# A change to a kernel

A Trainium2 kernel in raw Bass. Each change is traced through the code before it is run; then its result is given, and at the end why.

## The inputs

From the reference program:

~~~python
D_MODEL = 1024
BATCH = 1
SEQ = 512
DEPTH = 4
DEC_BATCH = 8
DEC_SEQ = 8
PAST_LEN = 1024
PAGE_SIZE = 128
N_MIXERS = 3
N_GMLP_LAYERS = (DEPTH + 2) // 3
N_CONV_LAYERS = (DEPTH + 1) // 3
N_MLA_LAYERS = DEPTH // 3
ALPHA = (2.0 * DEPTH) ** 0.25
BETA = (8.0 * DEPTH) ** -0.25
LN_EPS = 1e-5
RMS_EPS = 1e-6
GMLP_DIM = 2 * D_MODEL
GMLP_GROUPS = 8
GMLP_CHUNK = 128
CONV_WIDTH = 31
MLA_HEADS = 8
MLA_Q_RANK = 384
MLA_KV_RANK = 256
MLA_NOPE = 128
MLA_ROPE = 64
MLA_V = 128
ROPE_THETA = 10000.0
Q_BLOCK = 128
MLA_SCALE = (MLA_NOPE + MLA_ROPE) ** -0.5
FFN_DIM = ((8 * D_MODEL + 3 * 256 - 1) // (3 * 256)) * 256
kernel_name = 'hybrid_gmlp_conformer_mla_adaln_deepnorm_step'
~~~

The reference program's inputs, by name, type and shape:

~~~text
x_prompt: float32 [1, 512, 1024]
x_sample: float32 [8, 8, 1024]
cache_ckv: float32 [1, 80, 128, 256]
cache_krope: float32 [1, 80, 128, 64]
state_conv: float32 [1, 8, 30, 1024]
page_table: int32 [8, 8]
c_prompt: float32 [1, 1024]
c_sample: float32 [8, 1024]
ada_w: float32 [4, 1024, 6144]
ada_b: float32 [4, 6144]
ln_mix_g: float32 [4, 1024]
ln_mix_b: float32 [4, 1024]
ln_ffn_g: float32 [4, 1024]
ln_ffn_b: float32 [4, 1024]
ffn_w_gate: float32 [4, 1024, 2816]
ffn_w_up: float32 [4, 1024, 2816]
ffn_w_down: float32 [4, 2816, 1024]
gmlp_w_in: float32 [2, 1024, 4096]
gmlp_ln_g: float32 [2, 2048]
gmlp_ln_b: float32 [2, 2048]
gmlp_w_s: float32 [2, 8, 128, 128]
gmlp_b_s: float32 [2, 8, 128]
gmlp_w_out: float32 [2, 2048, 1024]
conv_w_pw1: float32 [1, 1024, 2048]
conv_b_pw1: float32 [1, 2048]
conv_w_dw: float32 [1, 31, 1024]
conv_b_dw: float32 [1, 1024]
conv_ln_g: float32 [1, 1024]
conv_ln_b: float32 [1, 1024]
conv_w_pw2: float32 [1, 1024, 1024]
conv_b_pw2: float32 [1, 1024]
mla_w_down: float32 [1, 1024, 704]
mla_g_q: float32 [1, 384]
mla_g_kv: float32 [1, 256]
mla_w_uq: float32 [1, 384, 1536]
mla_w_uk: float32 [1, 256, 8, 128]
mla_w_uv: float32 [1, 256, 8, 128]
mla_w_o: float32 [1, 1024, 1024]
~~~

## The kernel

This version passes the check below. Parts that the changes do not touch are left out, as marked.

~~~python
from contextlib import ExitStack
import numpy as np
import concourse.bass as bass
from concourse import mybir
F32 = mybir.dt.float32
F32R = mybir.dt.float32r
I32 = mybir.dt.int32
ACT = mybir.ActivationFunctionType
ALU = mybir.AluOpType
AX = mybir.AxisListType
P = 128
D = 1024
KT = D // P
SEQ = 512
DEC_B, DEC_T = 8, 8
NS = DEC_B * DEC_T
TOK = SEQ + NS
HALF = TOK // 2
HP = SEQ - HALF
TT = 5
DEPTH = 4
NC = 1 + DEC_B
# ... lines 23 to 30 left out
HEADS, NOPE, ROPE, VD = 8, 128, 64, 128
QR, KVR = 384, 256
DOWN = QR + KVR + ROPE
PAGES, PAGE = 8, 128
PAST = PAGES * PAGE
R = HEADS * DEC_T
ALPHA = (2.0 * DEPTH) ** 0.25
LN_EPS, RMS_EPS = 1e-5, 1e-6
SCALE = (NOPE + ROPE) ** -0.5
NEG = -1e30
UNIT = 1024
SLOTS, BANKS = 5, 4
# ... lines 43 to 49 left out
    last = 4 + (l % 3 == 0)
    return {5: 3, 9: 4, 13: 4, 17: last}, 8 - last
def ada_behind(l, m):
    return ada_groups(l)[0].get(m, 0) if l < DEPTH else 0
def ada_used_by(l, m):
    return ADA_FIRST + sum(n for t, n in ada_groups(l)[0].items() if t <= m)
def ada_ring(l):
# ... lines 57 to 62 stand in the diff
FULL = SAMPLES + DEC_B * (CTX + DEC_T)
XW = SEQ + QT * (TG - 1)
class Tally:
    def __init__(self, start=0):
        self.n = start
    def up(self, k=1):
        self.n += k
        return self.n
# ... lines 71 to 81 left out
def trunk(nc, A, O):
    ctx = ExitStack()
    with ctx:
        def sem(name):
            return ctx.enter_context(nc.semaphore(name))
# ... lines 87 to 94 left out
        def sb(name, shape, dt=F32):
# ... lines 96 to 110 left out
        ident = sb("ident", [P, P])
# ... lines 112 to 124 left out
        pt_sb = sb("pt_sb", [1, DEC_B * PAGES], I32)
# ... lines 126 to 209 left out
        sp_ = at("sp_", [P, PAST + P], F32, qr_at)
        spT = at("spT", [P, PAGES + 1, P], F32, qr_at + size([P, PAST + P]))
        qas = sp3("qas", [P, 2, DEC_B, HEADS, DEC_T])
        mk = Place(kn_at, size([P, HEADS, SEQ]), "mla-kn")
        pgrT = mk("pgrT", [P, PAST])
        scx = mk("scx", [P, KVR])
# ... lines 216 to 222 left out
        smask = ml("smask", [P, DEC_B // 2, P])
        cmask = ml("cmask", [P, P])
        att = ml("att", [P, 4, 8])
        satt = ml("satt", [P, 8])
# ... lines 227 to 235 left out
        pgT = ms("pgT", [P, 2, 2, PAST])
        pgrs = [ms("pgr0", [P, PAGES, 2, ROPE])]
# ... lines 238 to 253 left out
        pgs = (pg_a, pg_b, pg_c)
# ... lines 255 to 263 left out
        pb = ctx.enter_context(nc.psum_tensor("pb", [P, 8, 512], F32))
        const_in = sem("const_in")
        const_made = sem("const_made")
        raw_full = [sem(f"raw_full{i}") for i in range(SLOTS)]
# ... lines 268 to 277 left out
        acc_ready = sem("acc_ready")
        acc_free = sem("acc_free")
        aux_ready = sem("aux_ready")
        aux_free = sem("aux_free")
# ... lines 282 to 339 left out
        nm_ready = sem("nm_ready")
        sc_free = sem("sc_free")
        p_ready = sem("p_ready")
        pt_ready = sem("pt_ready")
        pt_copied = sem("pt_copied")
        mask_in = sem("mask_in")
# ... lines 346 to 351 stand in the diff
        yt_ready = sem("yt_ready")
        yt_copied = sem("yt_copied")
        mv_ready = sem("mv_ready")
        sd_ready = sem("sd_ready")
        rs_ready = sem("rs_ready")
# ... lines 357 to 363 left out
        def per_row(t, e, m):
            r = t[:, e % RING_T, m, :]
            return r[:, 0:1], r[:, 1:NC].unsqueeze(2).to_broadcast([P, DEC_B, DEC_T])
        def bt(ap):
            return ap.rearrange("p (b t) -> p b t", b=DEC_B)
        def full_s(ap):
            return ap[:, SAMPLES:].rearrange("p (b t) -> p b t", b=DEC_B)
# ... lines 371 to 384 left out
        DCH = ((0, 256), (256, 256), (512, 192))
        class Plan:
# ... lines 387 to 394 left out
            def product(self, n, *done):
                self.products += n
                for u in done:
                    self.freed[u] = self.products
        plan = Plan()
# ... lines 400 to 403 left out
        def plan_down_norm(w, k0, kt, by_half=False):
# ... lines 405 to 435 left out
        def plan_conv(l):
            j = l // 3
            for m in range(KT):
# ... lines 439 to 445 left out
                else:
                    plan.product(3, us[0])
                    plan.product(1, us[1])
                plan.mark[l, m] = len(plan.srcs)
            plan_down_norm(A["conv_w_pw2"][j], 0, KT, by_half=True)
        def plan_mla(l):
            j = l // 3
            wd, wq = A["mla_w_down"][j], A["mla_w_uq"][j]
            for c, (c0, n) in enumerate(DCH):
                us = [plan.unit(wcols(wd, 4 * kh, 4 * kh + 4, c0, n)) for kh in range(2)]
                first_two(c, us)
            wr = wq.rearrange("(k p) (h n) -> k p h n", p=P, h=HEADS)
            for c in range(2):
                u = plan.unit(*[wr[k, :, 4 * c:4 * c + 4, NOPE:] for k in range(3)])
                plan.product(TT, u)
            for h in range(HEADS):
                u = plan.unit(wcols(wq, 0, 3, h * (NOPE + ROPE), NOPE))
                plan.product(2, u)
                if h:
                    plan.product(1)
            plan.product(1)
# ... lines 467 to 473 stand in the diff
            for n, (first, count) in enumerate(GU):
                for m in range(first, first + count):
                    if m == 1:
                        continue
                    us = [plan.unit(wcols(w, 0, KT, (m + e) * P, P)) for e in range(2 if m == 0 else 1) for w in (wg, wu)]
                    if m == 0:
                        plan.product(4)
                        for u in us:
                            plan.product(1, u)
                        m = 1
                    else:
                        plan.product(3, us[0])
                        plan.product(1, us[1])
                    plan.mark[l, "m", m] = len(plan.srcs)
                if n < 2:
                    plan_down_all(wd, first, count)
                    plan.mark[l, "d", n] = len(plan.srcs)
            plan_down_norm(wd, GU[2][0], GU[2][1])
            plan.mark[l, "end"] = len(plan.srcs)
        plan.product(2 * TT)
        for l in range(DEPTH):
            (plan_gmlp, plan_conv, plan_mla)[l % 3](l)
            plan.mark[l, "mix"] = len(plan.srcs)
            plan_ffn(l)
        N_UNITS = len(plan.srcs)
        landed = []
# ... lines 500 to 506 stand in the diff
        tail_banks = {}
        def tail_rows(tt):
            return P if tt < TT - 1 else NS
        def first_order(n_blocks):
# ... lines 511 to 517 left out
        ada_b = A["ada_b"].rearrange("l (m c) -> (l m) c", c=P)
        loads = [
            (ident[:], A["c_ident"]),
# ... lines 521 to 523 left out
        for n, name in enumerate(("ln_mix_g", "ln_mix_b", "ln_ffn_g", "ln_ffn_b")):
            loads.append((stage[32 * n:32 * n + 32, 2, :], A[name].rearrange("l (m c) -> (l m) c", c=P)))
        row = 0
# ... lines 527 to 531 left out
        def _(sp):
            for dst, src in loads[0::2]:
                sp.dma_start(dst, src).then_inc(const_in, 16)
            U = Tally()
            def load_to(end):
                while U.n < end:
                    u = U.n
                    s = u % SLOTS
                    if u >= SLOTS:
                        sp.wait_ge(acc_ready, plan.freed[u - SLOTS])
                    at_ = 0
                    for src in plan.srcs[u]:
                        words = src.shape[1] * src.shape[2]
                        sp.dma_start(w_raw[:, s, at_:at_ + words].rearrange("p (k n) -> p k n", k=src.shape[1]), src
                                     ).then_inc(raw_full[s], 16)
                        at_ += words
                    U.up()
            AP = Tally(KT)
            def ada_to(l, end):
                while AP.n < ADA_PAIRS * l + min(ada_ring(l) if l else ADA_PAIRS, end):
                    p = AP.n - ADA_PAIRS * l
                    g, k = divmod(p, KT)
                    if l == 0:
                        buf, full, _, free = ada_place(p)
# ... lines 556 to 560 left out
                    sp.dma_start(buf.unsqueeze(1), wcols(A["ada_w"][l], k, k + 1, g * 2048, 2048)).then_inc(full, 16)
# ... lines 562 to 572 left out
            def ffn(l):
# ... lines 574 to 584 left out
                else:
                    load_to(plan.mark[l, "mix"])
                    for n, name in enumerate(("ln_ffn_g", "ln_ffn_b")):
                        sp.dma_start(fgb[:, n], A[name][l].partition_broadcast(P)).then_inc(fgb_in, 16)
# ... lines 589 to 592 left out
            for l in range(DEPTH):
# ... lines 594 to 610 left out
                elif l % 3 == 1:
                    conv_in = plan.mark[l, KT - 1]
                    load_to(conv_in + 3)
                    sp.wait_ge(acc_ready, plan.freed[conv_in - 1])
                    ada_conv_to(l, 20)
                    load_to(conv_in + 5)
                    ada_conv_to(l, 24)
                    a_n.up(16)
                else:
                    load_to(plan.mark[l, "q"] - HEADS)
                    sp.wait_ge(d_ready, 1 + TT)
                    sp.dma_start(uv0[:], A["mla_w_uv"][j].rearrange("(c p) h v -> p c (h v)", p=P)
                                 ).then_inc(uv_full, 16)
                    sp.dma_start(cmask[:], A["c_causal"]).then_inc(mask_in, 16)
                    pairs = A["c_smask"].rearrange("r (p b) c -> b r p c", b=2)
                    for b in range(2):
                        sp.dma_start(smask[R * b:R * (b + 1)], pairs[b]).then_inc(mask_in, 16)
                    load_to(plan.mark[l, "q"])
                    sp.wait_ge(pt_in, 16)
                    sp.wait_ge(vt_free, 8)
                    for p in range(DEC_B // 2):
# ... lines 632 to 649 stand in the diff
                ffn(l)
                a_n.up(2 * FFN // P)
            def y_rows(tt, cols):
                dst = (O["y_prompt"][0, tt * P:(tt + 1) * P, cols] if tt < TT - 1
                       else O["y_sample"].rearrange("b t d -> (b t) d")[:, cols])
                sp.dma_start(dst, yt[0:tail_rows(tt), tt, cols]).then_inc(y_out, 16)
# ... lines 656 to 676 left out
        def _(pool):
# ... lines 678 to 695 left out
            def conv(l):
                for m in range(KT):
# ... lines 698 to 706 left out
                    nc.gpsimd.tensor_tensor(prods[m % 2][:], win, one(wdT, m).unsqueeze(1).unsqueeze(1)
                                            .to_broadcast([P, DEC_B, DEC_T, CW]), ALU.mult).then_inc(prod_ready, 1)
# ... lines 709 to 712 left out
                    if m == 3:
                        pool.wait_ge(xa_ready, 16 * (2 * l + 1))
                        xs = xa[:, :, SEQ:].rearrange("p m (b t) -> p m b t", b=DEC_B)
                        nc.gpsimd.tensor_tensor(xs, xs, gbw[:, :, 1:NC].unsqueeze(3)
                                                .to_broadcast([P, KT, DEC_B, DEC_T]), ALU.add).then_inc(bias_in, 1)
            for l in range(DEPTH):
                if l % 3 == 1:
                    conv(l)
                elif l % 3 == 2:
# ... lines 722 to 727 left out
                    pool.wait_ge(pg_used, 3)
# ... lines 729 to 737 left out
        def _(pe):
# ... lines 739 to 755 left out
            def mm(out, lhsT, rhs, start, stop):
                return nc.tensor.matmul(out, lhsT, rhs, start=start, stop=stop)
            def ada_pair(p, first, end, conv_bank=None):
# ... lines 759 to 765 left out
                if l == 0:
                    buf, full, count, _ = ada_place(pl)
# ... lines 768 to 797 left out
            def acc_bank():
                pe.wait_ge(acc_free, G.n + 1)
                return G.n % BANKS
            def aux_bank():
                pe.wait_ge(aux_free, X.n + 1)
                return BANKS + X.n % BANKS
            def product(out, ks, w_at, parts, w_moves=False):
                return part_product(out, ks, w_at, parts, True, True, w_moves)
# ... lines 806 to 838 left out
            def transposes(parts):
                b = aux_bank()
                for n, (c0, src) in enumerate(parts):
                    rows, cols = src.shape
                    last = nc.tensor.transpose(pb[0:cols, b, c0:c0 + rows], src, ident[0:rows, 0:rows])
                last.then_inc(aux_ready, 1)
                X.up()
# ... lines 846 to 869 left out
            def two_banks(t, h):
                banks = []
# ... lines 872 to 1188 left out
            def mla(l):
# ... lines 1190 to 1223 left out
                for k in range(3):
                    for tt in range(TT):
                        rows = (ckv[:, tt, k * P:(k + 1) * P] if k < 2
# ... lines 1227 to 1237 left out
                def absorb(h):
# ... lines 1239 to 1243 left out
                    last.then_inc(acc_ready, 1)
# ... lines 1245 to 1264 left out
                pe.wait_ge(aux_free, X.n + BANKS)
# ... lines 1266 to 1269 left out
                pe.wait_ge(acc_free, G.n + BANKS)
# ... lines 1271 to 1273 left out
                pe.wait_ge(aux_free, X.n + BANKS)
# ... lines 1275 to 1293 left out
                def contexts(n):
                    qb, h = divmod(n, HEADS)
                    pe.wait_ge(pt_copied, n + 1)
                    pe.wait_ge(acc_free, G.n + BANKS - 1)
                    for kb in range(qb + 1):
                        last = mm(pb[:, n % 2, 0:P], vtok[:, kb, h * P:(h + 1) * P], pT[:, n % 2, kb, :],
                                  kb == 0, kb == qb)
                    last.then_inc(acc_ready, 1)
# ... lines 1302 to 1313 left out
                        scores(i + 2)
                    for n in (2 * i, 2 * i + 1):
                        contexts(n)
                pe.wait_ge(sc_free, NA)
                pe.wait_ge(pt_copied, NA)
# ... lines 1319 to 1349 stand in the diff
                                mm(pair_rows(b, n, k1 - k0), qas[:, c, 2 * p + n].rearrange("p h t -> p (h t)"), k,
                                   c == 0, False)
                        for n in range(2):
                            rows = slice(ROPE * n, ROPE * (n + 1))
# ... lines 1354 to 1364 stand in the diff
                    if p + 1 < PAIRS:
                        turn_pages(p + 1)
# ... lines 1367 to 1398 stand in the diff
                        G.up()
                AR.up(16)
                down_norm(KT, by_half=True, between=last_samples, early=early)
            for l in range(DEPTH):
                (gmlp, conv, mla)[l % 3](l)
                for n, (first, count) in enumerate(GU):
# ... lines 1405 to 1413 left out
        def _(act):
            fn = nc.scalar.activation
            G, Q, SV, VNA, KA, LA = Tally(), Tally(), Tally(), Tally(), Tally(), Tally()
            for dst, src in loads[1::2]:
                act.dma_start(dst, src).then_inc(const_in, 16)
            act.dma_start(x_in[:, 0:4, :], A["x_prompt"][0].rearrange("(t p) d -> p t d", p=P)).then_inc(x_full, 16)
            act.dma_start(x_in[0:NS, 4, :], A["x_sample"].rearrange("b t d -> (b t) d")).then_inc(x_full, 16)
            for p in range(KT):
                buf, loaded, _, _ = ada_place(p)
                act.dma_start(buf.unsqueeze(1), wcols(A["ada_w"][0], p, p + 1, 0, 2048)).then_inc(loaded, 16)
# ... lines 1424 to 1429 left out
            def square(m0, m1, h):
                act.wait_ge(y_ready, YR.up())
                fn(sq[:, m0:m1, half_cols(h)], xa[:, m0:m1, half_cols(h)], ACT.Square).then_inc(sq_ready, 1)
# ... lines 1433 to 1438 left out
            def deviation(t, h):
                b_mean, b_sq = stat_banks[t, h]
                act.wait_ge(mean_ready, MN.up())
                fn(sqt[:, h, :], pb[:, b_mean, 0:HALF], ACT.Square).then_inc(sq_ready, 1)
                act.wait_ge(var_ready, SV.up())
                fn(pb[:, b_sq, 0:HALF], pb[:, b_sq, 0:HALF], ACT.Sqrt, bias=epsl[:, 0:1]).then_inc(std_ready, 1)
            def apply(t, early, loads=None):
                for h in range(2):
# ... lines 1447 to 1451 left out
                    for g in range(2):
# ... lines 1453 to 1455 left out
                        for i in range(4):
# ... lines 1457 to 1459 left out
                            for dst in (hf[:, g, i, 0:w], h_hi[:, m, h * HALF:h * HALF + w]):
                                last = fn(dst, xa[:, m, h * HALF:h * HALF + w], ACT.Identity,
                                          scale=cs[:, t % RING_T, m, 0:1], bias=cb[:, t % RING_T, m, 0:1])
# ... lines 1463 to 1470 left out
            def residuals(t):
                act.wait_ge(h_ready, 4 * (t + 1))
                for h in range(2):
                    for m in range(KT):
                        fn(xa[:, m, half_cols(h)], xa[:, m, half_cols(h)], ACT.Identity,
                           scale=ag[:, t, m:m + 1], bias=ab[:, t, m:m + 1]).then_inc(xa_ready, 1)
            def final():
                def copy_out(n, tt, q):
                    rows = tail_rows(tt)
# ... lines 1480 to 1487 left out
                def standard(out, rows, tt, cols):
                    fn(out, yt[0:rows, tt, cols], ACT.Identity, scale=rs[0:rows, tt:tt + 1],
                       bias=nmr[0:rows, tt:tt + 1]).then_inc(xh_ready, 1)
# ... lines 1491 to 1498 left out
                for tt in range(2, TT):
                    rows = tail_rows(tt)
# ... lines 1501 to 1534 left out
            def gmlp(l):
# ... lines 1536 to 1549 left out
                def normalise_v(g):
# ... lines 1551 to 1555 left out
                    for tt in range(TT):
                        last = fn(vn[:, g % 2, tt, :], v_sb[:, tt, g * 256:(g + 1) * 256], ACT.Identity,
                                  scale=vrs[:, tt:tt + 1], bias=vnb[:, tt:tt + 1])
# ... lines 1559 to 1593 left out
            def conv(l):
# ... lines 1595 to 1600 left out
                def spread(m):
# ... lines 1602 to 1604 left out
                    for q in range(QT):
                        src = full[QC * q:QC * (q + 1), m % 3, 0:XW]
                        src = bass.AP(tensor=src.tensor, offset=src.offset, ap=[src.ap[0], [1, QT], [1, XW]])
                        dst = x4[:, m % 2, q]
# ... lines 1609 to 1625 left out
                for h in range(2):
                    for m in range(KT):
# ... lines 1628 to 1632 left out
                        for dst in (hf[:, g, i, :], a_hi[:, m, half_cols(h)]):
                            last = fn(dst, yc[:, m, half_cols(h)], ACT.Silu,
                                      scale=par[:, C_CG + m:C_CG + m + 1], bias=par[:, C_CB + m:C_CB + m + 1])
# ... lines 1636 to 1640 left out
            def mla_loads():
                act.dma_start(rtab[:], A["c_rope"]).then_inc(mla_in, 16)
                act.dma_start(gqk[:, 0:QR], A["mla_g_q"][0].partition_broadcast(P)).then_inc(mla_in, 16)
                act.dma_start(gqk[:, QR:], A["mla_g_kv"][0].partition_broadcast(P)).then_inc(mla_in, 16)
# ... lines 1645 to 1648 left out
            def mla(l):
# ... lines 1650 to 1652 left out
                def square_sums(n, width, c0, tts):
# ... lines 1654 to 1659 left out
                    fn(part_, part_, ACT.Sqrt, scale=1.0 / width, bias=epsl[:, 1:2]).then_inc(ssq_ready, 1)
                square_sums(0, QR, 0, range(TT))
                for q in range(4):
                    act.wait_ge(uk_ready, q + 1)
                    fn(ukT[:, 2 * q:2 * q + 2, :].rearrange("p h c -> p (h c)"),
                       pb[:, BANKS + (turn_at[0] + q) % BANKS, :], ACT.Copy).then_inc(aux_free, 1)
                square_sums(1, KVR, QR, range(4))
                square_sums(1, KVR, QR, range(4, TT))
                for k in range(3):
                    act.wait_ge(kt_ready, k + 1)
                    fn(ckvT[:, k, 0:SEQ] if k < 2 else krT[:, 0:SEQ], pb[:, k, :], ACT.Copy).then_inc(kt_copied, 1)
                fn(ckvT[:, :, SEQ:], pb[:, 3, 0:2 * P].rearrange("p (k t) -> p k t", k=2)[:, :, NS:], ACT.Copy
                   ).then_inc(kt_copied, 1)
                fn(krT[:, SEQ:], pb[:, 3, 2 * P + NS:3 * P], ACT.Copy).then_inc(kt_copied, 1)
# ... lines 1674 to 1682 left out
                for n in range(HEADS):
                    act.wait_ge(kvt_ready, n + 1)
                    fn(kn[:, n, :],
                       pb[:, BANKS + (expand_at[0] + n) % BANKS, :], ACT.Copy).then_inc(aux_free, 1)
                def values(tt, banks):
                    for q, b in enumerate(banks):
                        act.wait_ge(kvt_ready, HEADS + 2 * tt + q + 1)
                        fn(vtok[:, tt, q * 512:(q + 1) * 512], pb[:, b, :], ACT.Copy).then_inc(vt_free, 1)
# ... lines 1691 to 1693 left out
                def expo(n):
                    N = (n // HEADS + 1) * P
                    act.wait_ge(nm_ready, n + 1)
                    if n >= 4:
                        act.wait_ge(pt_ready, n - 3)
                    fn(pexp[:, n % 4, 0:N], pb[:, SCORE_BANKS[n % 4], 0:N], ACT.Exp, scale=SCALE,
                       bias=att[:, n % 4, 0:1], accum_out=att[:, n % 4, 1:2])
# ... lines 1701 to 1707 left out
                for n in range(NA):
                    N = (n // HEADS + 1) * P
                    act.wait_ge(pt_ready, n + 1)
                    if n >= 2:
                        act.wait_ge(acc_ready, G.n - 1)
                    fn(pT[:, n % 2, :, :].rearrange("p k q -> p (k q)")[:, 0:N], pb[:, 6 + n % 2, 0:N], ACT.Copy
                       ).then_inc(pt_copied, 1)
                    G.up()
# ... lines 1716 to 1734 stand in the diff
                G.up(4)
            firsts = (gmlp_first, conv_first, mla_first)
            apply(0, firsts[0])
            for l in range(DEPTH):
                (gmlp, conv, mla)[l % 3](l)
                apply(2 * l + 1, first_gates)
                for n, (first, count) in enumerate(GU):
# ... lines 1742 to 1751 left out
        def _(dve):
# ... lines 1753 to 1755 left out
            def aux():
                dve.wait_ge(aux_ready, XR.up())
                b = BANKS + X.n % BANKS
                X.up()
                return b
# ... lines 1761 to 1764 left out
            dve.sem_inc(acc_free, BANKS)
            dve.sem_inc(aux_free, BANKS)
            dve.sem_inc(a_ready, 8)
            for n in range(2):
                dve.sem_inc(vo_done[n], 16)
# ... lines 1770 to 1774 left out
            for c0, rows in ((C_ADA, P), (C_ADA + P, DEPTH * ADA_M - P), (C_LN, P), (C_PW1, C_END - C_PW1)):
                v.tensor_copy(par[:, c0:c0 + rows], pb[:, aux(), 0:rows]).then_inc(aux_free, 1)
            dve.drain().then_inc(coef_ready, 1)
            for tt in range(TT):
                n = P if tt < 4 else NS
                for q in range(2):
                    dve.wait_ge(acc_ready, G.n + 1)
                    v.tensor_copy(xa[:, 4 * q:4 * q + 4, tt * P:tt * P + n],
                                  pb[:, G.n % BANKS, :].rearrange("p (m t) -> p m t", m=4)[:, :, 0:n]
                                  ).then_inc(acc_free, 1)
# ... lines 1785 to 1787 left out
            def ln_rows(kind, l):
                c0 = C_LN + 32 * kind + KT * l
                return par[:, c0:c0 + KT]
            AC, PR = Tally(), Tally()
            def ada_copy():
                dve.wait_ge(ada_used, PR.n)
                v.tensor_copy(ada_row[:], pb[:, BANKS + X.n % BANKS, :]).then_inc(aux_free, 1)
                X.up()
                dve.drain().then_inc(ada_copied, 1)
            def ada_part():
                dve.wait_ge(ada_used, PR.n)
                v.tensor_copy(ada_row[:], pb[:, BANKS + X.n % BANKS, :]).then_inc(aux_free, 1)
                X.up()
            def ada_rest(l):
                dve.drain()
                dve.wait_ge(ada_used, PR.up(ada_groups(l)[1]))
                v.tensor_tensor(ada_row[:], ada_row[:], pb[:, BANKS + X.n % BANKS, :], ALU.add).then_inc(aux_free, 1)
                X.up()
                dve.drain().then_inc(ada_copied, 1)
            def ada_coefs(l, g):
                def add(dst, e):
# ... lines 1809 to 1813 left out
                def scaled(t):
                    n = t % 2
                    tr = t % RING_T
                    if t:
                        gain, bias = [ln_rows(2 * (1 - n) + e, l - 1 + n).unsqueeze(2).to_broadcast([P, KT, NC])
# ... lines 1819 to 1830 left out
                bk = aux()
# ... lines 1832 to 1852 left out
            def add_norm(e, m, h):
# ... lines 1854 to 1860 left out
                last_ = v.scalar_tensor_tensor(out=y, in0=ps[:, 0:w], scalar=gp, in1=y, op0=ALU.mult, op1=ALU.add)
                if h:
                    dve.drain()
                    ys = one(xa, m, slice(SEQ, TOK))
                    last_ = v.tensor_tensor(ys, ys, ps[:, HP:HALF], ALU.add)
# ... lines 1866 to 2185 left out
            def conv(l):
# ... lines 2187 to 2219 left out
                def taps(m, more):
# ... lines 2221 to 2226 left out
                    if m:
                        dve.wait_ge(ysq_ready, m)
                        for acc, y in ((s_sum, yc[:, m - 1, :]), (s_sq, sqy[:, (m - 1) % 2, :])):
                            last_ = v.tensor_tensor(acc[:], acc[:], y, ALU.add)
# ... lines 2231 to 2238 left out
                    for dst, n, c0 in ((st_p, CTX, 0), (st_s, NS, P)):
                        last_ = v.tensor_copy(dst[:, m * P:(m + 1) * P], pb[0:n, b, c0:c0 + P])
# ... lines 2241 to 2279 left out
            def down_tokens(c, tt):
                c0, n = DCH[c]
                dve.wait_ge(acc_ready, G.n + 1)
                if tt == TT - 1:
                    ps, dst = pb[:, G.n % BANKS, 0:n], dtok[:, tt, c0:c0 + n]
# ... lines 2285 to 2294 left out
            def mla(l):
                half = ROPE // 2
                sample_pairs(h_both_d)
                def scale_queries():
# ... lines 2299 to 2302 left out
                    for tt in range(TT):
                        last_ = v.scalar_tensor_tensor(out=dtok[:, tt, 0:QR], in0=dtok[:, tt, 0:QR],
# ... lines 2305 to 2377 left out
                def evac_q(h, hf_):
                    dve.wait_ge(acc_ready, G.n + 1)
                    v.tensor_copy(qn[:, h, half_cols(hf_)], pb[:, G.n % BANKS, 0:HALF]).then_inc(acc_free, 1)
                    G.up()
                def evac_absorbed(h):
                    dve.wait_ge(acc_ready, G.n + 1)
                    v.tensor_copy(qas[:, :, :, h, :], pb[:, G.n % BANKS, 0:2 * NS]
                                  .rearrange("p (c b t) -> p c b t", c=2, b=DEC_B)).then_inc(acc_free, 1)
# ... lines 2386 to 2397 left out
                for q in range(4):
                    v.tensor_copy(qrT[:, q, 0:SEQ], pb[:, aux(), :]).then_inc(aux_free, 1)
                    ps = pb[:, aux(), NS:P]
                    for n in range(2):
                        for hh in range(2):
                            last_ = v.tensor_copy(
                                qrs[ROPE * n:ROPE * (n + 1), :, 2 * q + hh, :],
                                ps[ROPE * hh:ROPE * (hh + 1)].rearrange("p (a b t) -> p b a t", b=2, t=DEC_T)[:, n])
                    last_.then_inc(aux_free, 1)
                dve.wait_ge(mask_in, 48)
                NA = 4 * HEADS
                def maxima(n):
# ... lines 2410 to 2417 left out
                    v.tensor_scalar(att[:, n % 4, 0:1], att[:, n % 4, 3:4], -SCALE, None, ALU.mult
                                    ).then_inc(nm_ready, 1)
                def scale_rows(n):
# ... lines 2421 to 2424 left out
                    v.tensor_scalar(pexp[:, n % 4, 0:N], pexp[:, n % 4, 0:N], att[:, n % 4, 2:3], None, ALU.mult
                                    ).then_inc(p_ready, 1)
                def evac_context(n):
                    qb, h = divmod(n, HEADS)
                    dve.wait_ge(acc_ready, G.n + 1)
                    v.tensor_copy(qn[:, h, qb * P:(qb + 1) * P], pb[:, n % 2, 0:P]).then_inc(acc_free, 1)
# ... lines 2431 to 2435 left out
                for i in range(NA // 2):
# ... lines 2437 to 2439 left out
                    if i:
                        for n in (2 * i - 2, 2 * i - 1):
                            evac_context(n)
                    if i + 2 < NA // 2:
                        for n in (2 * i + 4, 2 * i + 5):
# ... lines 2445 to 2495 stand in the diff
                          ).then_inc(acc_free, 1)
                    dve.drain().then_inc(a_ready, 8)
                    G.up()
                dve.wait_ge(kv_out, 64)
                down_norm(2 * l, ffn_first, by_half=True, between=sample_values)
            for t in range(1, 2 * DEPTH):
                l, n = divmod(t, 2)
                v.tensor_scalar(ag[:, t, :], ln_rows(2 * (1 - n), l - 1 + n), ALPHA, None, ALU.mult)
                v.tensor_scalar(ab[:, t, :], ln_rows(2 * (1 - n) + 1, l - 1 + n), ALPHA, None, ALU.mult)
# ... lines 2505 to 2539 left out
def constants():
# ... lines 2541 to 2543 left out
    row = np.arange(HEADS * DEC_T) % DEC_T
    col = np.arange(P) - NS
    smask = np.full((HEADS * DEC_T, DEC_B, P), NEG, f)
# ... lines 2547 to 2559 left out
def kernel(**inputs):
# ... lines 2561 to 2564 left out
    feeds, A, O = {}, {}, {}
    for name, a in arrays.items():
        feeds["in_" + name] = a
        A[name] = nc.dram_tensor("in_" + name, a.shape, mybir.dt.from_np(a.dtype), kind="ExternalInput").ap()
    for name, shape in OUTS_.items():
        O[name] = nc.dram_tensor("out_" + name, shape, F32, kind="ExternalOutput").ap()
# ... lines 2571 to 2573 left out
~~~

## The check

Each version is built for the chip and then run in the instruction-level simulator with its race detector on. The run must end, and the outputs must be finite and agree with the reference within bounds. A version can fail by a data race, a semaphore race, a deadlock, NaN or inf, wrong values, a read of memory that it has not written, or a refusal by the build. The simulator fills memory that was never written with NaN and refuses most reads of bytes that still belong to an earlier tile. The race detector takes semaphore waits and drains, with what follows from them, as order. Queue order serves between TensorE's matmuls and transposes, except in the row-tile case below; on another engine it does not order a compute instruction's write after an earlier compute instruction's read, whatever the distance. It also counts as data races, when nothing orders them, two engines on one PSUM bank and 32-partition quadrant, reads included; two matmuls from different row tiles of one tiling mode into one bank and quadrant; and two Pool instructions in which different Q7 cores both read or both write the same 16 partitions, the cores being counted from each operand's start partition. A wait on an engine's compute instruction covers its earlier compute instructions. Most reads of SBUF or PSUM bytes last written under another tensor's name are refused, padding included.

## Change 1, to the kernel above

~~~diff
--- before.py
+++ after.py
@@ -57,6 +57,9 @@
     return 16 if l % 3 == 1 else ADA_PAIRS
 RING_T = 4
 SCORE_BANKS = (4, 5, 2, 3)
+PAIRS = DEC_B // 2
+TURNS = 10
+ACT_TURNS = (0, 6, 7)
 C_ADA, C_LN, C_PW1, C_DW, C_CG, C_CB, C_PW2, C_C = 0, 192, 320, 336, 344, 352, 360, 368
 C_END = C_C + NC * KT
 SAMPLES = CTX + SEQ + 2
@@ -346,6 +349,17 @@
         pt_in = sem("pt_in")
         pg_full = [sem(f"pg_full{i}") for i in range(3)]
         pg_used = sem("pg_used")
+        pages_turned = sem("pages_turned")
+        turns_act = sem("turns_act")
+        turns_dve = sem("turns_dve")
+        ss_ready = sem("ss_ready")
+        sp_ready = sem("sp_ready")
+        sp_turned = sem("sp_turned")
+        spt_act = sem("spt_act")
+        spt_dve = sem("spt_dve")
+        ctx_ready = sem("ctx_ready")
+        ctx_turned = sem("ctx_turned")
+        ctxs_done = sem("ctxs_done")
         se_ready = sem("se_ready")
         uv_full = sem("uv_full")
         fgb_in = sem("fgb_in")
@@ -467,7 +481,7 @@
             plan.mark[l, "q"] = len(plan.srcs)
             plan.product(4 * HEADS)
             plan.mark[l, "contexts"] = plan.products
-            plan.product(5 * DEC_B + 1)
+            plan.product(1)
             plan_down_norm(A["mla_w_o"][j], 0, KT, by_half=True)
         def plan_ffn(l):
             wg, wu, wd = A["ffn_w_gate"][l], A["ffn_w_up"][l], A["ffn_w_down"][l]
@@ -500,7 +514,17 @@
         for u in range(N_UNITS):
             landed.append(16 * len(plan.srcs[u]) + (landed[u - SLOTS] if u >= SLOTS else 0))
         block = ctx.enter_context(nc.Block())
-        score_banks = {}
+        def turns_of(p, by_act):
+            return [TURNS * p + i for i in range(TURNS) if (i in ACT_TURNS) == by_act]
+        def turn_copied(n):
+            by_act = n % TURNS in ACT_TURNS
+            done = sum((i % TURNS in ACT_TURNS) == by_act for i in range(n + 1))
+            return (turns_act if by_act else turns_dve), done
+        def turn_dst(n):
+            i = n % TURNS
+            if i >= 8:
+                return pgrT[:, (i - 8) * 512:(i - 7) * 512]
+            return pgT[:, i // 4, i // 2 % 2, i % 2 * 512:(i % 2 + 1) * 512]
         expand_at = []
         turn_at = []
         stat_banks = {}
@@ -632,18 +656,19 @@
                         if p == 2:
                             sp.wait_ge(acc_ready, plan.mark[l, "contexts"])
                         if p >= 3:
-                            load_to(plan.mark[l, "q"] + SLOTS)
                             sp.wait_ge(pg_used, p - 2)
                         for b in range(2):
-                            for g in range(PAGES):
-                                n = (2 * p + b) * PAGES + g
-                                page = sp.value_load(pt_sb[0:1, n:n + 1], min_val=0,
-                                                     max_val=A["cache_ckv"].shape[1] - 1)
+                            n = (2 * p + b) * PAGES
+                            _, pages = nc.values_load_multi_w_load_instructions(
+                                pt_sb[0:1, n:n + PAGES], engines=[mybir.EngineType.SP], min_val=0,
+                                max_val=A["cache_ckv"].shape[1] - 1)
+                            for g, page in enumerate(pages):
                                 sp.dma_start(pgs[p % 3][:, b, g, :].unsqueeze(1), A["cache_ckv"][j, bass.ds(page, 1)]
                                              .rearrange("a p c -> p a c")).then_inc(pg_full[p % 3], 16)
                                 sp.dma_start(pgrs[p % 3][:, g, b, :].unsqueeze(1), A["cache_krope"][j, bass.ds(page, 1)]
                                              .rearrange("a p c -> p a c")).then_inc(pg_full[p % 3], 16)
-                    sp.wait_ge(nm_ready, 4 * HEADS + DEC_B // 2)
+                    load_to(plan.mark[l, "q"] + SLOTS)
+                    sp.wait_ge(nm_ready, 4 * HEADS + PAIRS)
                     sp.dma_start(uv[:], A["mla_w_uv"][j].rearrange("(c p) h v -> p c (h v)", p=P)
                                  ).then_inc(uv_full, 16)
                     a_n.up(16)
@@ -1319,31 +1344,23 @@
                 pe.wait_ge(acc_free, G.n + BANKS)
                 def turn_pages(p):
                     pe.wait_ge(pg_full[p % 3], 16 * 32 * (p // 3 + 1))
-                    for n in range(2):
-                        for c in range(2):
-                            for q in range(2):
-                                b = acc_bank()
-                                for i in range(4):
-                                    last = nc.tensor.transpose(pb[:, b, i * P:(i + 1) * P],
-                                                               pgs[p % 3][:, n, 4 * q + i, c * P:(c + 1) * P], ident[:])
-                                last.then_inc(acc_ready, 1)
-                                G.up()
-                    for q in range(2):
-                        b = acc_bank()
+                    for n in range(TURNS * p, TURNS * (p + 1)):
+                        if n >= BANKS:
+                            pe.wait_ge(*turn_copied(n - BANKS))
+                        q, c, b = n % TURNS % 2, n % TURNS // 2 % 2, n % TURNS // 4
                         for i in range(4):
-                            last = nc.tensor.transpose(pb[:, b, i * P:(i + 1) * P], pgrs[p % 3][:, 4 * q + i, :, :]
-                                                       .rearrange("p n r -> p (n r)"), ident[:])
-                        last.then_inc(acc_ready, 1)
-                        G.up()
+                            rows = (pgs[p % 3][:, b, 4 * q + i, c * P:(c + 1) * P] if b < 2
+                                    else pgrs[p % 3][:, 4 * q + i, :, :].rearrange("p n r -> p (n r)"))
+                            last = nc.tensor.transpose(pb[:, n % BANKS, i * P:(i + 1) * P], rows, ident[:])
+                        last.then_inc(pages_turned, 1)
                 def pair_rows(bank, n, width):
                     return pb[R * n:R * (n + 1), bank, 0:width]
                 def sample_scores(p):
-                    pe.wait_ge(acc_free, G.n + BANKS)
-                    score_banks[p] = []
+                    pe.wait_ge(turns_act, len(ACT_TURNS) * (p + 1))
+                    pe.wait_ge(turns_dve, (TURNS - len(ACT_TURNS)) * (p + 1))
                     for q in range(3):
                         k0, k1 = (q * 512, (q + 1) * 512) if q < 2 else (TOK - P, TOK)
-                        b = aux_bank()
-                        score_banks[p].append(b)
+                        b = BANKS + q
                         for c in range(2):
                             for n in range(2):
                                 k = pgT[:, n, c, k0:k1] if q < 2 else ckvT[:, c, k0:k1]
@@ -1354,11 +1371,14 @@
                             k = pgrT[rows, k0:k1] if q < 2 else krT[rows, k0:k1]
                             last = mm(pair_rows(b, n, k1 - k0), qrs[rows, p].rearrange("p h t -> p (h t)"), k,
                                       False, True)
-                        last.then_inc(aux_ready, 1)
-                        X.up()
-                def turn_context():
-                    transposes([(c * P, scx[:, c * P:(c + 1) * P]) for c in range(2)])
-                PAIRS = DEC_B // 2
+                        last.then_inc(ss_ready, 1)
+                def turn_context(p):
+                    pe.wait_ge(pg_used, p + 1)
+                    for c in range(2):
+                        last = nc.tensor.transpose(pb[:, 6, KVR + c * P:KVR + (c + 1) * P], scx[:, c * P:(c + 1) * P],
+                                                   ident[:])
+                    if p == PAIRS - 1:
+                        last.then_inc(ctx_turned, 1)
                 turn_pages(0)
                 for p in range(PAIRS):
                     sample_scores(p)
@@ -1367,32 +1387,34 @@
                     else:
                         early = take_units(1)
                         half_product(early[0], KT, 0, (a_hi, a_lo), a_waits=AR.n)
-                    if p:
-                        pe.wait_ge(aux_free, context)
-                        turn_context()
-                    pe.wait_ge(aux_free, X.n + BANKS - (1 if p else 0))
-                    for q in range(2):
-                        transposes([(i * P, sp_[:, (4 * q + i) * P:(4 * q + i + 1) * P]) for i in range(4)])
-                    transposes([(0, sp_[:, PAST:])])
-                    pe.wait_ge(aux_free, X.n + BANKS)
-                    b = aux_bank()
+                    for q in range(3):
+                        pe.wait_ge(sp_ready, 3 * p + q + 1)
+                        if q == 2 and p:
+                            turn_context(p - 1)
+                        for i in range(4 if q < 2 else 1):
+                            g = 4 * q + i
+                            c0 = i * P if q < 2 else P
+                            last = nc.tensor.transpose(pb[:, BANKS + q, c0:c0 + P], sp_[:, g * P:(g + 1) * P], ident[:])
+                        last.then_inc(sp_turned, 1)
                     for g in range(PAGES + 1):
+                        if g == 0:
+                            pe.wait_ge(spt_act, p + 1)
+                        elif g % 4 == 0:
+                            pe.wait_ge(spt_dve, 2 * p + g // 4)
                         for n in range(2):
-                            last = mm(pair_rows(b, n, KVR), spT[:, g, R * n:R * (n + 1)],
+                            last = mm(pair_rows(7, n, KVR), spT[:, g, R * n:R * (n + 1)],
                                       pgs[p % 3][:, n, g, :] if g < PAGES else ckv[:, 4, :], g == 0, g == PAGES)
-                    last.then_inc(aux_ready, 1)
-                    X.up()
-                    context = X.n + BANKS
+                    last.then_inc(ctx_ready, 1)
                 def last_samples(m):
                     if m == 1:
-                        pe.wait_ge(aux_free, context)
-                        turn_context()
+                        turn_context(PAIRS - 1)
                     elif m == 2:
-                        pe.wait_ge(aux_free, X.n + BANKS)
                         pe.wait_ge(uv_full, 32)
                         b = acc_bank()
                         for h in range(HEADS):
                             for c in range(2):
+                                if h == 0 and c == 0:
+                                    pe.wait_ge(ctxs_done, 1)
                                 last = mm(pb[:, b, h * NS:(h + 1) * NS], uv[:, c, h * P:(h + 1) * P], ctxs[:, c, h, :],
                                           c == 0, c == 1)
                         last.then_inc(acc_ready, 1)
@@ -1716,19 +1738,29 @@
                     if n % 2 and n + 4 < NA:
                         expo(n + 3)
                         expo(n + 4)
-                for p in range(DEC_B // 2):
+                def copy_turns(turns):
+                    for n in turns:
+                        act.wait_ge(pages_turned, n + 1)
+                        fn(turn_dst(n), pb[:, n % BANKS, :], ACT.Copy).then_inc(turns_act, 1)
+                copy_turns(turns_of(0, True))
+                for p in range(PAIRS):
                     if p == 2:
                         act.wait_ge(pg_used, 2)
                         for q in range(4):
                             hs = slice(2 * q, 2 * q + 2)
                             fn(a_hi[:, hs, 0:SEQ], qn[:, hs, 0:SEQ], ACT.Copy).then_inc(ah_ready, 1)
+                    turns = turns_of(p + 1, True) if p + 1 < PAIRS else []
+                    copy_turns(turns[:1])
                     act.wait_ge(nm_ready, NA + p + 1)
                     for q in range(3):
                         k0, k1 = (q * 512, (q + 1) * 512) if q < 2 else (PAST, PAST + P)
-                        fn(sp_[:, k0:k1], pb[:, score_banks[p][q], 0:k1 - k0], ACT.Exp, scale=SCALE,
-                           bias=satt[:, 0:1], accum_out=satt[:, 1 + q:2 + q])
+                        fn(sp_[:, k0:k1], pb[:, BANKS + q, 0:k1 - k0], ACT.Exp, scale=SCALE,
+                           bias=satt[:, 0:1], accum_out=satt[:, 1 + q:2 + q]).then_inc(sp_ready, 1)
                     act.drain().then_inc(se_ready, 1)
-                G.up(5 * DEC_B + 1)
+                    copy_turns(turns[1:])
+                    act.wait_ge(sp_turned, 3 * p + 1)
+                    fn(spT[:, 0:4, :].rearrange("p g r -> p (g r)"), pb[:, BANKS, :], ACT.Copy).then_inc(spt_act, 1)
+                G.up(1)
                 KA.up(16)
                 down_norm()
             def mla_first():
@@ -2445,51 +2477,51 @@
                             maxima(n)
                 for n in (NA - 2, NA - 1):
                     evac_context(n)
-                def evac_pages():
-                    for dst in [pgT[:, n, c, q * 512:(q + 1) * 512] for n in range(2) for c in range(2)
-                                for q in range(2)] + [pgrT[:, q * 512:(q + 1) * 512] for q in range(2)]:
-                        dve.wait_ge(acc_ready, G.n + 1)
-                        v.tensor_copy(dst, pb[:, G.n % BANKS, :]).then_inc(acc_free, 1)
-                        G.up()
+                def copy_turns(turns):
+                    for n in turns:
+                        dve.wait_ge(pages_turned, n + 1)
+                        v.tensor_copy(turn_dst(n), pb[:, n % BANKS, :]).then_inc(turns_dve, 1)
                 def evac_sample_context(p):
-                    bk = aux()
+                    if p == PAIRS - 1:
+                        dve.wait_ge(ctx_turned, 1)
                     for c in range(2):
-                        last_ = v.tensor_copy(
+                        v.tensor_copy(
                             ctxs[:, c, :, 2 * DEC_T * p:2 * DEC_T * (p + 1)]
                             .rearrange("p h (b t) -> p h b t", b=2),
-                            pb[:, bk, c * P:(c + 1) * P].rearrange("p (b h t) -> p h b t", b=2, h=HEADS))
-                    last_.then_inc(aux_free, 1)
-                evac_pages()
-                PAIRS = DEC_B // 2
+                            pb[:, 6, KVR + c * P:KVR + (c + 1) * P].rearrange("p (b h t) -> p h b t", b=2, h=HEADS))
+                copy_turns(turns_of(0, False))
                 for p in range(PAIRS):
-                    banks = [aux() for _ in range(3)]
-                    assert banks == score_banks[p]
-                    m_ = pb[:, banks[2], 0:P]
-                    v.tensor_tensor(m_, m_, smask[:, p, :], ALU.add)
-                    dve.drain()
                     for q in range(3):
-                        v.reduce_max(satt[:, 5 + q:6 + q], pb[:, banks[q], 0:512 if q < 2 else P], AX.X)
+                        dve.wait_ge(ss_ready, 3 * p + q + 1)
+                        row = pb[:, BANKS + q, 0:512 if q < 2 else P]
+                        if q == 2:
+                            v.tensor_tensor(row, row, smask[:, p, :], ALU.add)
+                            dve.drain()
+                        v.reduce_max(satt[:, 5 + q:6 + q], row, AX.X)
                     dve.drain()
                     v.reduce_max(satt[:, 4:5], satt[:, 5:8], AX.X)
                     dve.drain()
                     v.tensor_scalar(satt[:, 0:1], satt[:, 4:5], -SCALE, None, ALU.mult).then_inc(nm_ready, 1)
-                    if p + 1 < PAIRS:
-                        evac_pages()
+                    turns = turns_of(p + 1, False) if p + 1 < PAIRS else []
+                    copy_turns(turns[:5])
                     dve.wait_ge(se_ready, p + 1)
-                    dve.sem_inc(aux_free, 3)
                     v.reduce_sum(satt[:, 4:5], satt[:, 1:4], AX.X)
                     dve.drain()
                     v.reciprocal(satt[:, 4:5], satt[:, 4:5])
                     dve.drain()
+                    copy_turns(turns[5:])
+                    dve.wait_ge(sp_turned, 3 * p + 2)
+                    v.tensor_copy(spT[:, 4:8, :].rearrange("p g r -> p (g r)"), pb[:, BANKS + 1, :]
+                                  ).then_inc(spt_dve, 1)
+                    dve.wait_ge(sp_turned, 3 * p + 3)
                     if p:
                         evac_sample_context(p - 1)
-                    for q in range(2):
-                        v.tensor_copy(spT[:, 4 * q:4 * q + 4, :].rearrange("p g r -> p (g r)"), pb[:, aux(), :]
-                                      ).then_inc(aux_free, 1)
-                    v.tensor_copy(spT[:, 8, :], pb[:, aux(), 0:P]).then_inc(aux_free, 1)
-                    v.tensor_scalar(scx[:], pb[:, aux(), 0:KVR], satt[:, 4:5], None, ALU.mult).then_inc(aux_free, 1)
+                    v.tensor_copy(spT[:, 8, :], pb[:, BANKS + 2, P:2 * P]).then_inc(spt_dve, 1)
+                    dve.wait_ge(ctx_ready, p + 1)
+                    v.tensor_scalar(scx[:], pb[:, 7, 0:KVR], satt[:, 4:5], None, ALU.mult)
                     dve.drain().then_inc(pg_used, 1)
                 evac_sample_context(PAIRS - 1)
+                dve.drain().then_inc(ctxs_done, 1)
                 def sample_values():
                     dve.wait_ge(acc_ready, G.n + 1)
                     split(a_hi[:, :, SEQ:], a_lo[:, :, SEQ:], pb[:, G.n % BANKS, :].rearrange("p (h t) -> p h t", h=HEADS)
~~~

### Trace

1. Hunks in order.
 - Constants: `PAIRS` = 4, `TURNS` = 10, `ACT_TURNS` = (0, 6, 7).
 - Eleven semaphores: `pages_turned`, `turns_act`, `turns_dve`, `ss_ready`, `sp_ready`, `sp_turned`, `spt_act`, `spt_dve`, `ctx_ready`, `ctx_turned`, `ctxs_done`.
 - Plan: `product(5 * DEC_B + 1)` becomes `product(1)`.
 - Helpers `turns_of`, `turn_copied`, `turn_dst` (pgT, pgrT); `score_banks` goes.
 - SP: page indices loaded eight at a time; `load_to(q + SLOTS)` moves behind the page loop.
 - PE: page turns on banks 0-3 by `n % BANKS`; scores on 4, 5, 6; sp_ transposes on 4, 5, 6; context on 7; context transposes in bank 6 columns 256-511; `ctxs_done` wait at m == 2.
 - ACT: copies turns 0, 6, 7 of each ten, exps from banks 4-6, copies spT[0:4].
 - DVE: the other seven turns, maxima, spT[4:9], scx, ctxs.

2. Tallies. G drops by 40 on PE, on DVE (`evac_pages`, 4 x 10), in ACT's `G.up(5 * DEC_B + 1)` to `G.up(1)`, and in the plan (41 to 1). 40 % 4 = 0, so later banks keep their numbers. On PE, X drops by 3+3+1 per pair, plus 3 in-loop context turns and 1 at the end: 32. On DVE: 3+1+2+1+1 = 8 per pair, 32. The `aux_free` increments drop 3+1+2+1+1 = 8 per pair, also 32. All agree.

3. Page turn indices. For i = n % 10, PE takes q = i%2, c = i//2%2, b = i//4; `turn_dst` gives `pgT[:, i // 4, i // 2 % 2, ...i % 2...]`. i = 6: b 1, c 1, q 0 on both sides. i = 8, 9: b = 2, pgrT halves 0 and 1. Operands are [128, 512] each. Equal.

4. Bank reuse in turns. n = 0..3 have no copy wait; `pe.wait_ge(acc_free, G.n + BANKS)` with the `sc_free` and `pt_copied` waits stands before them. n = 4 waits turn 0 (turns_act 1); n = 10 waits turn 6 (turns_act 2); n = 11 turn 7 (3); n = 39 waits turn 35 (DVE, 21 + 5 = 26). Each copying engine goes in ascending order, so each count names the right copy. Closed.

5. Can the turns deadlock? p = 0: PE issues scores 0, then turns 10..19. Turn 14 needs copy 10, which ACT makes in `copy_turns(turns[:1])` before its `nm_ready` wait. Turns 15..19 need copies 11..15, exactly DVE's `turns[:5]`, after nm_ready and before `se_ready`. ACT's 16, 17 follow the exps, DVE's 18, 19 follow the reciprocal; both are needed only by scores 1 (turns_act 6, turns_dve 14). PE is past turn 19 by then. p = 1 and 2 repeat this; p = 3 has no turns. No cycle.

6. Is pgT overwritten while scores read it? The copy of turn 10 waits `pages_turned` 11, incremented by a PE transpose behind all of scores 0. At p = 0 ACT is a new writer of pgT: its wait on turn 0 inherits PE's `acc_free` wait, hence DVE's last context evacuation and everything earlier. Ordered.

7. Banks 4-6 within pair p. PE incs `ss_ready` 3p+1..3p+3; DVE reads each bank after its count, masks bank 6 columns 0-127, drains, takes the maximum, drains. nm_ready lets ACT exp. PE transposes into bank 4+q only after sp_ready 3p+q+1, so ACT has left that bank, and DVE left it before nm_ready. ACT reads bank 5 while PE writes bank 4: distinct banks. ACT then copies bank 4 after sp_turned 3p+1, DVE bank 5 after 3p+2, bank 6 after 3p+3.

8. Next pair's scores carry no wait for these readers by name. At g = 0 PE waited spt_act p+1 (bank 4), at g = 4 spt_dve 2p+1 (bank 5), at g = 8 spt_dve 2p+2, which also covers the earlier `evac_sample_context(p - 1)` read of bank 6. Closed.

9. Bank 6 sharing: scores 0-127, last transpose 128-255, context 256-511. `turn_context(p - 1)` comes after sp_ready 3p+3, so no accumulation is open and no reader is there; transposes clear only bits. DVE's sp_turned 3p+3 covers the context transposes before it in the PE queue. Final one: `pe.wait_ge(pg_used, 4)` is behind DVE's last bank 6 copy, and DVE waits `ctx_turned` 1. The name is used once, since l = 2 is the only MLA layer.

10. Bank 7 and scx. Context p writes bank 7; for p ≥ 1 PE passed pg_used p, whose drain follows the scx read. For p = 0 `pt_copied` NA covers it. DVE rewrites scx after ctx_ready p+1, behind PE's read of the old scx. spT[4:9] is rewritten after DVE saw ctx_ready p, and ACT's part after sp_turned 3p+1 of the new pair, behind the old context matmuls. sp_ is rewritten by ACT after nm_ready, itself after ss_ready behind the old transposes.

11. satt. Column 4: the reader `tensor_scalar(satt[:, 0:1], ...)` incs nm_ready, ACT waits it, and se_ready returns before `reduce_sum` writes: ordered. reduce_sum, reciprocal and the scx use are each split by a drain. Columns 1-3 are read before the next nm_ready; column 0 is rewritten after se_ready. Columns 5-7 have drains between pairs.

12. After the pairs. Removed `aux_free` waits: could a statistic matmul hit banks 4-7 too early? ACT's reads were met by spt_act 4, bank 7 by pg_used 4, DVE's bank 6 read by `ctxs_done` at m == 2. A statistic before that would need DVE's y, added after `evac_sample_context(3)` in DVE's order, so a wait on it covers the read. The internals of `down_norm` are left out. ctxs is drained into ctxs_done before the first matmul that reads it. PE reaches ctx_turned at m == 1 without needing ctxs_done: no cycle. The early half product uses banks 0-3 after scores 3 waited for all 40 copies.

13. SP. Pair 3 pages wait pg_used 1, reached with pages 0-2 alone. Then `load_to(q + SLOTS)` needs freed counts of units before q, long met; the early unit is wanted only at p = 3. The old order held it before that wait; either is live. uv waits nm_ready 36, after PE's last scores and, through PE, after ACT's and DVE's pgT writes. pg_used keeps its meaning for the ACT wait at 2 and Pool at 3.

14. Page indices: `pt_sb[0:1, n:n + PAGES]` with n = (2p+b)*8 reaches 56..63, inside 64. Eight values per call; how the builder's load helper spends registers is not shown, nor is the semaphore total (256 exist per core, as the Trainium skill says). Names: both local `PAIRS` assignments and all `score_banks` uses go together.

15. Weighing: no race, cycle or stale read was found. The riskiest access is the context transpose sharing bank 6 with the last sp_ transpose, closed by sp_ready 3p+3 before it and spt_dve 2p+2 after it. What remains is the unseen helper and the left-out statistics code. The forecast is a pass.

Verdict before the run: it passes the check (chance of passing: 86 in 100).

### Result

The version passed the check. It also gave the right result on a Trainium2 chip.

## Why change 1 passed

A near version failed with a data race:

~~~text
PsumBankConflict: PSUM bank conflict (core 0): PE WRITE(pb) and the earlier DVE READ(pb) both use PSUM bank 7, partitions 0-31, and nothing orders them: the earlier instruction is DVE instruction #1579 and engine PE is only synchronized with DVE instructions through #1573.
Prior Instruction I-33865 : DVE TensorCopy out=[dt.float32@ctxs_138_set+512:[[1024, 128], [64, 8], [1, 16]]] in=[dt.float32@pb_set+3968:[[4096, 128], [8, 8], [64, 2], [1, 8]]] 
[cut]
~~~

From that version to this one:

~~~diff
--- before.py
+++ after.py
@@ -1376,7 +1376,8 @@
                     pe.wait_ge(pg_used, p + 1)
                     for c in range(2):
-                        last = nc.tensor.transpose(pb[:, 7, KVR + c * P:KVR + (c + 1) * P], scx[:, c * P:(c + 1) * P],
+                        last = nc.tensor.transpose(pb[:, 6, KVR + c * P:KVR + (c + 1) * P], scx[:, c * P:(c + 1) * P],
                                                    ident[:])
-                    last.then_inc(ctx_turned, 1)
+                    if p == PAIRS - 1:
+                        last.then_inc(ctx_turned, 1)
                 turn_pages(0)
                 for p in range(PAIRS):
@@ -1387,8 +1388,8 @@
                         early = take_units(1)
                         half_product(early[0], KT, 0, (a_hi, a_lo), a_waits=AR.n)
-                    if p:
-                        turn_context(p - 1)
                     for q in range(3):
                         pe.wait_ge(sp_ready, 3 * p + q + 1)
+                        if q == 2 and p:
+                            turn_context(p - 1)
                         for i in range(4 if q < 2 else 1):
                             g = 4 * q + i
@@ -2482,10 +2483,11 @@
                         v.tensor_copy(turn_dst(n), pb[:, n % BANKS, :]).then_inc(turns_dve, 1)
                 def evac_sample_context(p):
-                    dve.wait_ge(ctx_turned, p + 1)
+                    if p == PAIRS - 1:
+                        dve.wait_ge(ctx_turned, 1)
                     for c in range(2):
                         v.tensor_copy(
                             ctxs[:, c, :, 2 * DEC_T * p:2 * DEC_T * (p + 1)]
                             .rearrange("p h (b t) -> p h b t", b=2),
-                            pb[:, 7, KVR + c * P:KVR + (c + 1) * P].rearrange("p (b h t) -> p h b t", b=2, h=HEADS))
+                            pb[:, 6, KVR + c * P:KVR + (c + 1) * P].rearrange("p (b h t) -> p h b t", b=2, h=HEADS))
                 copy_turns(turns_of(0, False))
                 for p in range(PAIRS):
@@ -2509,10 +2511,10 @@
                     dve.drain()
                     copy_turns(turns[5:])
-                    if p:
-                        evac_sample_context(p - 1)
                     dve.wait_ge(sp_turned, 3 * p + 2)
                     v.tensor_copy(spT[:, 4:8, :].rearrange("p g r -> p (g r)"), pb[:, BANKS + 1, :]
                                   ).then_inc(spt_dve, 1)
                     dve.wait_ge(sp_turned, 3 * p + 3)
+                    if p:
+                        evac_sample_context(p - 1)
                     v.tensor_copy(spT[:, 8, :], pb[:, BANKS + 2, P:2 * P]).then_inc(spt_dve, 1)
                     dve.wait_ge(ctx_ready, p + 1)
~~~

The tight spot is the PSUM bank that holds the transposed context while DVE reads it out. In this version `turn_context(p - 1)` writes bank 6, behind sp_ready 3p+3. DVE reads it after `dve.wait_ge(sp_turned, 3 * p + 3)` and before the spT[8] copy that increments `spt_dve`. PE waits for that increment at g = 8 (2p+2), so the next scores into bank 6 come after the read. Bank 7 has one DVE reader, the scx scaling, and `pg_used` covers it.

In the near version the context transposes shared bank 7 with the context product. At g = 0 PE waits only `spt_act`, an ACT copy, so its first product into bank 7 could run beside DVE's `evac_sample_context(p - 1)`. The message fits: pb+3968 = 7*512 + 256 + 128 is bank 7, c = 1, and ctxs+512 is c = 1 at argument 0, so the pair is p = 1. The PE writer is not named; likely the g = 0 product.

The deciding rule is in the message: a PE write and a DVE read on one bank and quadrant need an order. The Trainium skill's PSUM page states the same hazard for the chip, disjoint columns included.

The trace in hindsight. The forecast was right. Steps 8 and 9 decided it, with step 10 for bank 7: the context read of bank 6 lies before `spt_dve` 2p+2, and PE waits for `pg_used` before it reuses bank 7.

One false step. Step 5: "needed only by scores 1". Copies 16 to 19 are also awaited by turns 20 to 23 through `turn_copied(n - BANKS)`; those turns follow scores 1, so no cycle arises.

Step 12 guessed at the left-out `down_norm` ("would need DVE's y"), and step 14 left the page-load helper and the semaphore total open. The clean build and check, and the right result on the chip, settle the helper and the total, and show no race reported in the statistics.

To carry over. When coarse bank handshakes are replaced by per-purpose semaphores, check for each PSUM bank that the next PE write into it waits, directly or through another wait, for the last engine that read any columns of that bank, not only for the engine that feeds the write.
